# A change to a kernel

A Trainium2 kernel in raw Bass. Each change is traced through the code before it is run; then its result is given, and at the end why.

## The inputs

From the reference program:

~~~python
D_MODEL = 1024
BATCH = 1
SEQ = 256
DEPTH = 1
N_BRANCH = 4
BRANCH_W = D_MODEL // 4
HEAD_DIM = 64
POOL_WINDOWS = (2, 4, 8, 16)
POOL_GROUP = BRANCH_W // len(POOL_WINDOWS)
FOX_HEADS = BRANCH_W // HEAD_DIM
DSA_HEADS = BRANCH_W // HEAD_DIM
IDX_HEADS = 4
IDX_DIM = 64
DSA_TOPK = 256
CONV_W = 31
CONV_CH = BRANCH_W
N_GROUPS = 4
EXPERTS_PER_GROUP = 4
N_EXPERTS = N_GROUPS * EXPERTS_PER_GROUP
TOP_K_INNER = 2
D_FF_EXPERT = D_MODEL // 2
Q_BLOCK = 128
LN_EPS = 1e-5
NEG_INF = -1e30
DEEPNORM_ALPHA = (2.0 * DEPTH) ** 0.25
DEEPNORM_BETA = (8.0 * DEPTH) ** -0.25
SPLIT_SIZES = (
    BRANCH_W,
    FOX_HEADS * HEAD_DIM,
    FOX_HEADS * HEAD_DIM,
    FOX_HEADS * HEAD_DIM,
    FOX_HEADS,
    DSA_HEADS * HEAD_DIM,
    HEAD_DIM,
    HEAD_DIM,
    IDX_HEADS * IDX_DIM,
    IDX_DIM,
    IDX_HEADS,
    2 * CONV_CH,
    N_BRANCH * D_MODEL,
)
P_TOTAL = sum(SPLIT_SIZES)
kernel_name = "hybrid_pool_fox_dsa_conv_hmoe_deepnorm"
def setup_inputs(seed: int = 0) -> dict:
    key = jax.random.key(seed)
    ks = jax.random.split(key, 32)
    L, D = DEPTH, D_MODEL
    f32 = jnp.float32
    nrm = lambda k, shape, s: (jax.random.normal(k, shape, f32) * s)
    return {
        "x": nrm(ks[0], (BATCH, SEQ, D), 1.0),
        "ln_in_g": 1.0 + nrm(ks[1], (D,), 0.05),
        "ln_in_b": nrm(ks[2], (D,), 0.05),
        "w_in": nrm(ks[3], (L, D, P_TOTAL), D ** -0.5),
        "b_forget": 3.0 + nrm(ks[4], (L, FOX_HEADS), 0.5),
        "b_gate": nrm(ks[5], (L, N_BRANCH * D), 0.1),
        "pool_w": nrm(ks[6], (L, len(POOL_WINDOWS), POOL_GROUP, POOL_GROUP), POOL_GROUP ** -0.5),
        "pool_scale": 1.0 + nrm(ks[7], (L, BRANCH_W), 0.1),
        "conv_dw": nrm(ks[8], (L, CONV_W, CONV_CH), CONV_W ** -0.5),
        "conv_b": nrm(ks[9], (L, CONV_CH), 0.02),
        "conv_ln_g": 1.0 + nrm(ks[10], (L, CONV_CH), 0.05),
        "conv_ln_b": nrm(ks[11], (L, CONV_CH), 0.05),
        "w_branch": nrm(ks[12], (L, N_BRANCH, BRANCH_W, D), BRANCH_W ** -0.5),
        "w_out": nrm(ks[13], (L, D, D), D ** -0.5 * DEEPNORM_BETA),
        "ln1_g": 1.0 + nrm(ks[14], (L, D), 0.05),
        "ln1_b": nrm(ks[15], (L, D), 0.05),
        "router_g": nrm(ks[16], (L, D, N_GROUPS), D ** -0.5),
        "router_g_b": nrm(ks[17], (L, N_GROUPS), 0.01),
        "router_e": nrm(ks[18], (L, D, N_EXPERTS), D ** -0.5),
        "router_e_b": nrm(ks[19], (L, N_EXPERTS), 0.01),
        "expert_w_gate": nrm(ks[20], (L, N_EXPERTS, D, D_FF_EXPERT), D ** -0.5),
        "expert_w_up": nrm(ks[21], (L, N_EXPERTS, D, D_FF_EXPERT), D ** -0.5),
        "expert_w_down": nrm(ks[22], (L, N_EXPERTS, D_FF_EXPERT, D), D_FF_EXPERT ** -0.5 * DEEPNORM_BETA),
        "ln2_g": 1.0 + nrm(ks[23], (L, D), 0.05),
        "ln2_b": nrm(ks[24], (L, D), 0.05),
    }
def setup_inputs(seed=0):
    import zlib
    import numpy as np
    out = dict(_drawn_inputs(seed))
    spreads = {}
    factors = {'b_forget': 37.096,
     'b_gate': 3.403,
     'conv_b': 5.38,
     'conv_ln_g': 3.383,
     'conv_ln_b': 5.323,
     'router_g_b': 24.32,
     'router_e_b': 24.201}
    for name, (base, spread) in spreads.items():
        noise = np.random.default_rng([zlib.crc32(name.encode()), seed]).standard_normal(out[name].shape)
        drawn = base * np.exp(spread * noise) if base else spread * noise
        out[name] = __import__('jax').numpy.asarray(drawn.astype(out[name].dtype))
    for name, factor in factors.items():
        out[name] = (out[name] * factor).astype(out[name].dtype)
    return out
~~~

## The kernel

This version passes the check below. Parts that the changes do not touch are left out, as marked.

~~~python
import concourse.bass as bass
from concourse import mybir
from contextlib import ExitStack
def hybrid_trunk_kernel(nc: bass.Bass, a: dict, out: bass.AP):
    F32 = mybir.dt.float32
    I32 = mybir.dt.int32
    ALU = mybir.AluOpType
    ACT = mybir.ActivationFunctionType
    AX = mybir.AxisListType
    P = 128
    T, D = a["x"].shape[1], a["x"].shape[2]
    TB = T // P
    KC = D // P
    HALF = 512
    BW = D // 4
    DH = 64
    NH = BW // DH
# ... lines 18 to 40 left out
    sizes = dict(pool=BW, fq=BW, fk=BW, fv=BW, ff=NH, dq=BW, dk=DH, dv=DH, iq=BW, ik=DH, iw=NH,
                 conv=2 * BW, gate=NB * D)
# ... lines 43 to 54 left out
    vec_src, ROW, at = [], {}, 0
    for name, src in (("ln_in_g", a["ln_in_g"].rearrange("(c p) -> c p", p=P)),
                      ("ln_in_b", a["ln_in_b"].rearrange("(c p) -> c p", p=P)),
# ... lines 58 to 64 left out
        ROW[name] = at
        vec_src.append((at, src))
        at += src.shape[0]
    NROW = at
    NIN = 2 * KC
    ctx = ExitStack()
    with ctx:
        def sb(name, shape, dt=F32):
            return ctx.enter_context(nc.sbuf_tensor(name, shape, dt))
        def sem(name):
            return ctx.enter_context(nc.semaphore(name))
# ... lines 76 to 98 left out
        hT = sb("hT", [P, KC, T])
        lnp = sb("lnp", [P, 2, D])
        work = sb("work", [P, TB, D])
        ln1p = sb("ln1p", [P, 2, D])
        hn = sb("hn", [P, TB, D])
        vrows = early(0, [P], NROW)
        NGATE = NB * KC
        grows = early(0, [P], NGATE)
        vcol = sb("vcol", [P, NROW + NGATE])
# ... lines 108 to 126 left out
        fv = early(1, [TB, BW])
        misc = sb("misc", [P, TB, DH + 2 * NH])
        wflat = work[:, :, :].rearrange("p a n -> p (a n)")
# ... lines 130 to 135 left out
        convT = hT[:, 2 * (NB - 1):2 * NB, :]
# ... lines 137 to 144 left out
        logit = [lflat[:, 2 * T:D].rearrange("p (h k) -> p h k", h=NH), early(3, [NH, T])]
        alibi = lflat[:, D:2 * D].rearrange("p (h k) -> p h k", h=NH)
# ... lines 147 to 149 left out
        mv = sb("mv", [P, TB, 6])
# ... lines 151 to 169 left out
        yhi = moe_rounded(D)
        ylo = moe_rounded(D)
# ... lines 172 to 175 left out
        h1lo = rounded[RING + 2][:, 0:TB * D].rearrange("p (t n) -> p t n", t=TB)
        h1hi = rounded[RING + 2][:, TB * D:2 * TB * D].rearrange("p (t n) -> p t n", t=TB)
        def by_rows(t):
            return work[:, t, :].rearrange("p (j q i) -> p j i q", i=4, q=P)
# ... lines 180 to 182 left out
        npass_i = sb("npass_i", [P, 1], I32)
        acc = hn
        bank = ctx.enter_context(nc.psum_tensor("bank", [P, 8, HALF], F32))
        def pair_bank(i):
            return bank[:, i:i + 2, :].rearrange("p a (j k) -> p (a j) k", j=2)
        s_x = [sem(f"x_loaded{t}") for t in range(TB)]
        s_vin = sem("ln_in_rows_loaded")
        s_vr = sem("other_vector_rows_loaded")
        s_bf = sem("forget_bias_loaded")
        s_small = sem("small_params_loaded")
        s_slot = [sem(f"slot{i}_loaded") for i in range(RING)]
        s_lnp = sem("ln_params_loaded")
        s_brlo = sem("branch_split")
        s_wbhi = sem("w_branch_quarter_rounded")
        s_wblo = [sem(f"w_branch{i}_quarter_rest_rounded") for i in range(2)]
        s_wohi = sem("w_out_quarter_rounded")
        s_wolo = sem("w_out_quarter_rest_rounded")
        s_mTlo = sem("merged_rest_rounded")
        s_const = sem("constants_built")
        s_ppad = sem("pool_rows_padded")
        s_idf = sem("identity_built")
        s_vT = sem("vector_rows_turned")
# ... lines 205 to 210 stand in the diff
        s_hTd = sem("hT_by_vector")
        s_hn = sem("hn_ready")
        UNITS = ["iq", "ikdk", "misc", "dq", "fq", "fk", "fv", "pool", "convb", "conva"]
        s_unit = sem("unit_projected")
        s_uout = {u: sem(f"{u}_out_of_psum") for u in UNITS}
        s_gate = sem("gate_projected")
        s_hThi = sem("hT_rounded")
        s_hTlo = sem("hT_rest_rounded")
        s_hi = sem("gate_quarter_rounded")
        s_lo = sem("gate_quarter_rest_rounded")
        s_whi = {u: sem(f"{u}_weights_quarter_rounded") for u in ("s_fox", "s_val", "s_conv")}
        s_wlo = {u: sem(f"{u}_weights_quarter_rest_rounded") for u in ("s_fox", "s_val", "s_conv")}
        s_gout = sem("gate_out_of_psum")
        s_gsig = [sem("first_half_gate_sigmoid_done"), sem("second_half_gate_sigmoid_done")]
        s_idx = sem("indexer_scores_in_psum")
        s_rel = sem("indexer_relu_done")
        s_relu_used = sem("indexer_relu_used")
        s_sel = sem("selection_done")
        s_ls = sem("log_sigmoid_steps")
        s_lsa = sem("log_sigmoid_by_scalar")
        s_lsb = sem("log_sigmoid_spread")
        s_cum = sem("cumulated_in_psum")
# ... lines 233 to 257 left out
        s_z1 = sem("layer1_normalised")
        s_zT = sem("layer1_turned")
# ... lines 260 to 335 left out
        IDXC, DSAC = BW + 2 * DH, BW + DH + 2 * NH
# ... lines 337 to 356 left out
        def _(sp):
            for t in range(TB):
                sp.dma_start(work[:, t, :], x_v[:, t, :]).then_inc(s_x[t], 16)
            d = slot("s_idx", IDXC)
            n = BW + DH
# ... lines 362 to 369 left out
            sp.dma_start(slot("s_fox"), w_in[:, :, col["fq"]:col["fq"] + 2 * BW]).then_inc(s_slot[2], 16)
            v = slot("s_val")
            sp.dma_start(v[:, :, 0:BW], w_in[:, :, col["pool"]:col["pool"] + BW]).then_inc(s_slot[3], 16)
            sp.dma_start(v[:, :, BW:2 * BW], w_in[:, :, col["fv"]:col["fv"] + BW]).then_inc(s_slot[3], 16)
            sp.dma_start(slot("s_conv"), w_in[:, :, col["conv"]:col["conv"] + 2 * BW])\
                .then_inc(s_slot[4], 16)
            for t in range(8):
                dq, n = divmod(t, NB)
                slot_free(sp, f"g{t}")
                c = col["gate"] + n * D + dq * HALF
# ... lines 380 to 403 left out
            def load_pairs(body, half, first):
                for n in range(first, BODY * 6):
# ... lines 406 to 420 left out
            sp.dma_start(out_v[:, 0, 0:HALF], work[:, 0, 0:HALF]).then_inc(s_out, 16)
            sp.wait_ge(s_fin, 3)
            sp.dma_start(out_v[:, 1, 0:HALF], work[:, 1, 0:HALF]).then_inc(s_out, 16)
            sp.wait_ge(s_out, 16 * 4)
        @block.gpsimd
        def _(pool):
# ... lines 427 to 445 left out
            link(pool.iota(disti[:, :], [[1, T]], base=1, channel_multiplier=0))
            for g, w in enumerate(WINDOWS):
                r = slice(DH * (g % 2), DH * (g % 2) + DH)
                link(pool.tensor_scalar(rcnt[r, g // 2, 0:PADP], disti[r, 0:PADP], float(w), None, ALU.min))
                link(pool.memset(rcnt[r, g // 2, PADP:T], 1.0 / w))
            link(pool.iota(disti[:, 0:CAP], [[1, CAP]], base=0, channel_multiplier=0))
            link(pool.tensor_copy(slot_no[:, :], disti[:, 0:CAP]))
            link(pool.iota(disti[:, 0:NG], [[-1, NG]], base=NG, channel_multiplier=0))
            link(pool.tensor_copy(desc4[:, :], disti[:, 0:NG]))
            pool.memset(hpad[:, :, 0:PADC], 0.0).then_inc(s_const, 1)
            def affine(t, dst, lnp, done):
                link(pool.tensor_tensor(dst[:, t, :], work[:, t, :], lnp[:, 0, :], ALU.mult))
                pool.tensor_tensor(dst[:, t, :], dst[:, t, :], lnp[:, 1, :], ALU.add).then_inc(done, 1)
            pw = a["pool_w"][0]
            for g in range(4):
                pool.dma_start(poolw[DH * (g % 2):DH * (g % 2) + DH, g // 2, :], pw[g]).then_inc(s_small, 16)
            pool.dma_start(rbias[:, 0:NG], a["router_g_b"][0].partition_broadcast(P)).then_inc(s_small, 16)
            pool.dma_start(rbias[:, NG:NG + NE], a["router_e_b"][0].partition_broadcast(P)).then_inc(s_small, 16)
            pool.dma_start(rw[:, :, 0:NG], a["router_g"][0].rearrange("(k p) n -> p k n", p=P)).then_inc(s_small, 16)
            pool.dma_start(rw[:, :, NG:NG + NE], a["router_e"][0].rearrange("(k p) n -> p k n", p=P))\
                .then_inc(s_small, 16)
            pool.wait_ge(s_lnp, 32)
# ... lines 468 to 474 stand in the diff
            pool.memset(pooled[1][:, :, 0:PADP], 0.0).then_inc(s_ppad, 1)
            for name in ("s_val", "s_conv"):
                for q in range(4):
                    c = slice(q * QUARTER, (q + 1) * QUARTER)
                    pool.wait_ge(s_whi[name], q + 1)
                    pool.tensor_tensor(rounded[SLOT[name]][:, c], ring[:, SLOT[name], c],
# ... lines 481 to 487 stand in the diff
            pool.memset(moe_r[:, moe_at[0] - 2 * D:moe_at[0]].bitcast(F32), 0.0).then_inc(m_ylo, 2)
        @block.scalar
        def _(act):
            nln = [0]
            def root(t):
                nln[0] += 1
# ... lines 494 to 500 stand in the diff
                                          bank[:, bk + 2 * t + k0 // (KC // 2), c * P:(c + 1) * P],
                                          ACT.Identity, bias=vcol[:, ROW[bias] + k:ROW[bias] + k + 1],
                                          scale=vcol[:, ROW[gain] + k:ROW[gain] + k + 1])
                last.then_inc(done, 1)
            for r, src in vec_src[:2]:
# ... lines 506 to 515 stand in the diff
            unit_bank = {u: 2 + i % 2 for i, u in enumerate(UNITS)}
            def unit(name):
                act.wait_ge(s_unit, UNITS.index(name) + 1)
                return bank[:, unit_bank[name], :].rearrange("p (c t) -> p c t", c=2)
            def relu(b):
                act.wait_ge(s_idx, b + 1)
                if b:
                    act.wait_ge(s_relu_used, b)
                n = (b + 1) * P
                act.activation(rel[:, :, 0:n], pair_bank(4)[:, :, 0:n], ACT.Relu).then_inc(s_rel, 1)
            u = unit("iq")
            act.activation(iqT[:, :, :], u, ACT.Copy).then_inc(s_uout["iq"], 1)
            u = unit("ikdk")
            for src, dst in ((slice(0, DH), ikT), (slice(DH, P), dkT)):
                for half in (slice(0, DH), slice(DH, P)):
# ... lines 531 to 537 stand in the diff
                    act.wait_ge(s_unit, used)
                loaded(act, name)
                for q in range(4):
                    c = slice(q * QUARTER, (q + 1) * QUARTER)
                    act.activation(rounded[ROUNDED_AT[name]][:, c], ring[:, SLOT[name], c], ACT.Copy)\
                        .then_inc(s_whi[name], 1)
            unit_rounded("s_fox")
            u = unit("misc")
            act.activation(misc[:, :, :], u[:, :, 0:DH + 2 * NH], ACT.Copy).then_inc(s_uout["misc"], 1)
            relu(0)
            act.wait_ge(s_ls, 1)
            act.activation(fs[:, 2], fs[:, 1], ACT.Exp, scale=-1.0).then_inc(s_lsa, 1)
            u = unit("dq")
            act.activation(dqT[:, :, :], u, ACT.Copy, scale=SCALE).then_inc(s_uout["dq"], 1)
            act.wait_ge(s_ls, 2)
            act.activation(fs[:, 4], fs[:, 3], ACT.Ln).then_inc(s_lsa, 1)
            relu(1)
            unit_rounded("s_val", 4)
            def tile_rounded(t):
                if t < 2:
                    act.wait_ge(s_unit, (8, 10)[t])
                else:
                    act.wait_ge(s_gate, 2 * (t - 1))
# ... lines 561 to 566 left out
            act.activation(fqT[:, :, :], u, ACT.Copy, scale=SCALE).then_inc(s_uout["fq"], 1)
# ... lines 568 to 572 left out
            def exps(i):
# ... lines 574 to 576 left out
                for hh in range(NH):
                    last = act.activation(logit[b][:, hh, 0:n], logit[b][:, hh, 0:n], ACT.Exp,
                                          bias=smx[:, i // TB, b, 0, hh:hh + 1],
# ... lines 580 to 582 left out
            def turned(kc):
# ... lines 584 to 595 left out
            def gate_out(t, b):
# ... lines 597 to 600 left out
                for c in (2 * b, 2 * b + 1):
                    r = NROW + n * KC + dq * 4 + c
                    last = act.activation(gated(4 * dq + c)[:, n, :], bank[:, b, c % 2 * T:(c % 2 + 1) * T],
                                          ACT.Sigmoid if dq else ACT.Identity, bias=vcol[:, r:r + 1])
# ... lines 605 to 620 left out
            turned(0)
            tile_rounded(2)
            gate_out(1, 0)
            turned(0)
            gate_out(1, 1)
            turned(1)
# ... lines 627 to 633 left out
            turned(0)
# ... lines 635 to 639 left out
            turned(0)
            tile_rounded(6)
            gate_out(5, 0)
            turned(1)
# ... lines 644 to 647 left out
            for q in range(2):
                r = slice(DH * q, DH * q + DH)
                for j in range(2):
                    c = ROW["pool_scale"] + j
                    last = act.activation(poolT[r, j, :], bank[r, 2 + q, j * T:(j + 1) * T],
                                          ACT.Copy, scale=vcol[r, c:c + 1])
# ... lines 654 to 673 left out
            for c in range(2):
                last = act.activation(convT[:, c, :], bank[:, 7, c * T:(c + 1) * T], ACT.Silu,
                                      bias=vcol[:, ROW["conv_ln_b"] + c:ROW["conv_ln_b"] + c + 1],
                                      scale=vcol[:, ROW["conv_ln_g"] + c:ROW["conv_ln_g"] + c + 1])
# ... lines 678 to 700 left out
            turned_rows(0, s_zT, 0, "ln1_g", "ln1_b", s_h1Ta)
            root(1)
            turned_rows(0, s_zT, 0, "ln1_g", "ln1_b", s_h1Ta, KC // 2)
            turned_rows(1, s_zT, 0, "ln1_g", "ln1_b", s_h1Ta)
# ... lines 705 to 707 left out
            for t in range(TB):
                act.activation(acc[:, t, :], work[:, t, :], ACT.Copy, scale=ALPHA).then_inc(m_acc, 1)
# ... lines 710 to 720 left out
            with act.Fori(0, act.snap(npass * (PAIRS // BODY))) as body:
                for j in range(BODY):
# ... lines 723 to 727 left out
                    act.wait_ge(m_g, it + 1)
                    act.activation(silu_g[:, :], bank[:, 0, :], ACT.Silu).then_inc(m_silu, 1)
                    act.wait_ge(m_hT, it + 1)
                    act.activation(hexT[:, :], bank[:, 4, :], ACT.Copy).then_inc(m_hTo, 1)
                    act.wait_ge(m_y0, it + 1)
                    act.activation(yhi[:, 0:HALF], bank[:, 5, :], ACT.Copy).then_inc(m_yhi, 1)
                    if j % 2:
                        act.wait_ge(m_xg, group * 4 + 5)
                        gathered(0).then_inc(m_xga, 1)
                    act.wait_ge(m_y, it + 1)
                    act.activation(yhi[:, HALF:D], bank[:, 6, :], ACT.Copy).then_inc(m_yhi, 1)
            root(0)
            root(1)
            for t in range(TB):
                act.wait_ge(s_fin, 2 * t + 2)
                act.dma_start(out_v[:, t, HALF:D], work[:, t, HALF:D]).then_inc(s_out, 16)
        @block.tensor
        def _(pe):
            def stay_warm(bk, n):
                for _ in range(n):
                    pe.transpose(bank[:, bk, 0:P], ident[:, :], ident[:, :])
            pe.wait_ge(s_idf, 1)
# ... lines 750 to 765 stand in the diff
                if i >= 2:
# ... lines 767 to 779 stand in the diff
                for t in range(TB):
                    for k in range(KC):
                        last = pe.matmul(o[:, t, 0:width], hT[:, k, t * P:(t + 1) * P],
                                         w[:, k, c0:c0 + width], start=(k == 0), stop=(k == KC - 1))
                last.then_inc(s_unit, 1)
            PRODUCTS = ((0, 0), (0, 1), (1, 0))
            def weight_parts(name):
                return [rounded_slot(ROUNDED_AT[name]), rounded_slot(SLOT[name])]
            def by_channel_parts(w, c0, rest=None):
                o = start_unit()
                for c in range(BW // P):
                    for k in range(KC):
                        if rest and c == 0 and k % 2 == 0:
                            pe.wait_ge(rest, k // 2 + 1)
                        for hpart, wpart in PRODUCTS:
                            last = pe.matmul(o[:, c, :], w[wpart][:, k, c0 + c * P:c0 + (c + 1) * P],
                                             hT_part[hpart][:, k, :], start=(k == 0 and hpart == wpart),
                                             stop=(k == KC - 1 and hpart == 1))
                last.then_inc(s_unit, 1)
            def by_token_parts(w, c0, rest):
                o = start_unit()
                for t in range(TB):
                    for k in range(KC):
                        if t == 0 and k % 2 == 0:
                            pe.wait_ge(rest, k // 2 + 1)
                        for hpart, wpart in PRODUCTS:
                            last = pe.matmul(o[:, t, :], hT_part[hpart][:, k, t * P:(t + 1) * P],
                                             w[wpart][:, k, c0:c0 + BW], start=(k == 0 and hpart == wpart),
                                             stop=(k == KC - 1 and hpart == 1))
                last.then_inc(s_unit, 1)
            def scores(qT, kT, shared, b, done):
                n = (b + 1) * P
                o = pair_bank(4)
                for j in range(2):
                    for par in range(2):
                        r = slice(DH * par, DH * par + DH)
                        k = kT[r, 0:n] if shared else kT[r, j, 0:n]
# ... lines 817 to 828 stand in the diff
            by_token(w, BW, DH + 2 * NH)
            pe.wait_ge(s_uout["iq"], 1)
            pe.wait_ge(s_uout["ikdk"], 1)
            scores(iqT, ikT, True, 0, s_idx)
            by_channel(w, 0, BW)
            pe.wait_ge(s_rel, 1)
            scores(iqT, ikT, True, 1, s_idx)
            pe.wait_ge(s_hTlo, 1)
            w = weight_parts("s_fox")
            by_channel_parts(w, 0, s_wlo["s_fox"])
            by_channel_parts(w, BW)
            pe.wait_ge(s_vr, 16 * (len(vec_src) - 1))
            pe.transpose(bank[:, 7, 0:NROW], vrows[:, :], ident[0:NROW, 0:NROW])
            pe.transpose(bank[:, 7, NROW:NROW + NGATE], grows[:, :], ident[0:NGATE, 0:NGATE]).then_inc(s_vT, 1)
            pe.wait_ge(s_lsb, 2)
            pe.wait_ge(s_const, 1)
            o = pair_bank(0)
            for hh in range(NH):
                h = 2 * (hh % 2) + hh // 2
                pe.matmul(o[:, hh, :], lsb[:, 0, h, :], tri[:, P:P + T], start=True, stop=False)
                pe.matmul(o[:, hh, :], lsb[:, 1, h, :], tri[:, 0:T], start=False, stop=True)
            pe.matmul(bank[:, 6, 0:NH], tri[:, P:2 * P], fs[:, 5, 0, :], start=True, stop=True)
            pe.matmul(bank[:, 6, NH:2 * NH], tri[:, 2 * P:3 * P], fs[:, 5, 0, :], start=True, stop=False)
# ... lines 852 to 854 left out
            by_token_parts(w, BW, s_wlo["s_val"])
# ... lines 856 to 863 left out
            by_channel_parts(w, BW, s_wlo["s_conv"])
# ... lines 865 to 990 left out
                            last = pe.matmul(o, w[wpart][:, 2 * n + kc, c % 4 * P:(c % 4 + 1) * P],
                                             br_part[bpart][:, n, kc, :], start=(kc == 0 and bpart == wpart),
                                             stop=(kc == 1 and wpart == 1))
                last.then_inc(s_up, 1)
            def out_part(c, t):
                for j in range(2):
                    w = [rounded_slot(i) for i in WO_PART[j]]
                    pe.wait_ge(s_mTlo, c + 1)
                    pe.wait_ge(s_wolo, c // 2 * 2 + j + 1)
                    for mpart, wpart in PRODUCTS:
                        last = pe.matmul(bank[:, 4 + 2 * t + j, :], merged_part(c, mpart)[:, t * P:(t + 1) * P],
                                         w[wpart][:, c, :], start=(c == 0 and mpart == wpart),
                                         stop=(c == KC - 1 and mpart == 1))
                    if c == KC - 1:
                        last.then_inc(s_o, 1)
                if (c, t) == (3, 1):
                    last.then_inc(s_ohalf, 1)
            for c in range(KC):
                up(c)
            for c in range(4):
                for t in range(TB):
                    out_part(c, t)
# ... lines 1013 to 1019 stand in the diff
                    pe.wait_ge(s_h1Td, 1)
                for k in range(KC):
                    last = pe.matmul(bank[0:NG + NE, 4 + t, 0:P], rw[:, k, :], hT[:, k, t * P:(t + 1) * P],
                                     start=(k == 0), stop=(k == KC - 1))
                last.then_inc(s_rtT, 1)
            for t in range(TB):
                pe.wait_ge(s_rtTo, t + 1)
                last = pe.transpose(bank[:, 6, t * 32:t * 32 + NG + NE], lgT[0:NG + NE, t * P:(t + 1) * P],
                                    ident[0:NG + NE, 0:NG + NE])
            last.then_inc(s_rt, 1)
            stay_warm(7, 24)
            pe.wait_ge(s_mask, 1)
            mask = rt[:, 12, :, :]
            o = bank[:, 1, 0:TB * NE]
            pe.matmul(o[:, 0:TB * NE], tri[:, P:2 * P], mask.rearrange("p t e -> p (t e)"),
                      start=True, stop=False)
            pe.matmul(o[:, NE:2 * NE], tri[:, 2 * P:3 * P], mask[:, 0, :], start=False, stop=True)\
                .then_inc(s_rank, 1)
            pe.matmul(bank[:, 7, 0:NE], tri[:, 2 * P:3 * P], mask[:, 0, :], start=True, stop=False)
            pe.matmul(bank[:, 7, 0:NE], tri[:, 2 * P:3 * P], mask[:, 1, :], start=False, stop=True)\
                .then_inc(s_tot, 1)
            def gather(b):
                for k in (2 * b, 2 * b + 1):
# ... lines 1043 to 1063 left out
            with pe.Fori(0, pe.snap(npass * (PAIRS // BODY))) as body:
                for j in range(BODY):
# ... lines 1066 to 1116 left out
                    def down(half, part):
                        w = weights(4 + part)
                        for f in (2 * part, 2 * part + 1):
                            for e in range(2):
                                last = pe.matmul(bank[CAP * e:CAP * e + CAP, 5 + half, :],
                                                 hexT[:, f * P + CAP * e:f * P + CAP * e + CAP],
                                                 w[:, e, f % 2 * D + half * HALF:f % 2 * D + (half + 1) * HALF],
# ... lines 1124 to 1143 left out
        def _(dve):
            n = [0]
            def chain(ins):
                n[0] += 1
                ins.then_inc(s_dch, 1)
                return n[0]
            def link(ins):
                dve.wait_ge(s_dch, chain(ins))
            nln = [0]
            def half_stats(t, src, i):
                link(dve.bn_stats(stats[:, t, i, :], src))
            def row_var(t, parts):
                link(dve.bn_aggr(mv[:, t, 0:2], stats[:, t, 0:parts, :]))
                dve.tensor_scalar(mv[:, t, 2:3], mv[:, t, 1:2], EPS, None, ALU.add).then_inc(s_var, 1)
            def row_stats(t, src, width):
                parts = (width + HALF - 1) // HALF
                for i in range(parts):
                    w = width // parts
                    last = dve.bn_stats(stats[:, t, i, :], src[:, i * w:(i + 1) * w])
                link(last)
                row_var(t, parts)
            def inverse_std(t):
                nln[0] += 1
                dve.wait_ge(s_std, nln[0])
# ... lines 1168 to 1184 stand in the diff
                                             bank[:, bk + 2 * t + 1, c * P:(c + 1) * P],
# ... lines 1186 to 1193 stand in the diff
                c = slice(q * QUARTER, (q + 1) * QUARTER)
                dve.wait_ge(s_whi["s_fox"], q + 1)
                dve.tensor_tensor(rounded[SLOT["s_fox"]][:, c], ring[:, SLOT["s_fox"], c],
                                  rounded[ROUNDED_AT["s_fox"]][:, c], ALU.subtract)\
                    .then_inc(s_wlo["s_fox"], 1)
            dve.wait_ge(s_uout["misc"], 1)
            dve.wait_ge(s_bf, 16)
            link(dve.tensor_tensor(fs[:, 0], misc[:, :, DH + NH:DH + 2 * NH],
                                   bforget[:, :].unsqueeze(1).broadcast_to([P, TB, NH]), ALU.add))
            link(dve.tensor_scalar(fs[:, 1], fs[:, 0], -1.0, None, ALU.mult))
            dve.tensor_tensor(fs[:, 1], fs[:, 0], fs[:, 1], ALU.max).then_inc(s_ls, 1)
            dve.wait_ge(s_lsa, 1)
            dve.tensor_scalar(fs[:, 3], fs[:, 2], 1.0, None, ALU.add).then_inc(s_ls, 1)
            def index_score(b):
                m = (b + 1) * P
                dve.wait_ge(s_rel, b + 1)
                for h in range(NH):
                    hh = 2 * (h % 2) + h // 2
                    w = misc[:, b, DH + h:DH + h + 1]
                    if h == 0:
                        ins = dve.tensor_scalar(score[b][:, :], rel[:, hh, 0:m], w, None, ALU.mult)
                    else:
                        ins = dve.scalar_tensor_tensor(out=score[b][:, :], in0=rel[:, hh, 0:m], scalar=w,
                                                       in1=score[b][:, :], op0=ALU.mult, op1=ALU.add)
                    link(ins)
                dve.tensor_tensor(score[b][:, :], score[b][:, :], causal[:, T - m:T], ALU.add)\
                    .then_inc(s_relu_used, 1)
                dve.wait_ge(s_relu_used, b + 1)
            def select(b):
# ... lines 1223 to 1226 left out
                link(dve.tensor_scalar(s, s, TAKEN / 2, NEG, ALU.is_gt, ALU.mult))
                link(dve.tensor_tensor(s, s, causal[:, T - (b + 1) * P:T], ALU.add))
# ... lines 1229 to 1245 left out
            dve.tensor_copy(vcol[:, NIN:NROW + NGATE], bank[:, 7, NIN:NROW + NGATE]).then_inc(s_vcol, 1)
            dve.wait_ge(s_cum, 1)
            dve.tensor_copy(cq[:, :, :], bank[:, 6, 0:TB * NH].rearrange("p (t h) -> p t h", t=TB))
            dve.scalar_tensor_tensor(out=fbias0[:, :, :], in0=pair_bank(0)[:, :, 0:P], scalar=-1.0,
                                     in1=causal[:, P:T].unsqueeze(1).broadcast_to([P, NH, P]),
                                     op0=ALU.mult, op1=ALU.add)
            dve.scalar_tensor_tensor(out=fbias1[:, :, :], in0=pair_bank(0), scalar=-1.0,
                                     in1=causal[:, :].unsqueeze(1).broadcast_to([P, NH, T]),
                                     op0=ALU.mult, op1=ALU.add).then_inc(s_cumo, 1)
# ... lines 1255 to 1259 left out
            def probs(i):
# ... lines 1261 to 1264 left out
                for hh in range(NH):
                    last = dve.tensor_scalar(logit[b][:, hh, :], logit[b][:, hh, :], s[:, 2, hh:hh + 1],
                                             None, ALU.mult)
                last.then_inc(s_prob, 1)
            def fox(b):
# ... lines 1270 to 1272 left out
                for hh in range(NH):
                    h = 2 * (hh % 2) + hh // 2
                    last = dve.scalar_tensor_tensor(out=logit[b][:, hh, :], in0=pair_bank(4)[:, hh, 0:m],
                                                    scalar=cq[:, b, h:h + 1], in1=fb[:, hh, :],
                                                    op0=ALU.add, op1=ALU.add)
                link(last)
                negmax(b)
            def dsa(b):
                m = (b + 1) * P
                for hh in range(NH):
                    h = 2 * (hh % 2) + hh // 2
                    last = dve.scalar_tensor_tensor(out=alibi[:, hh, 0:m], in0=dist[:, T - m:T],
                                                    scalar=-SLOPES[h], in1=score[b][:, :],
                                                    op0=ALU.mult, op1=ALU.add)
# ... lines 1287 to 1289 left out
                link(dve.tensor_tensor(logit[b][:, :, :], pair_bank(4)[:, :, 0:m], alibi[:, :, 0:m], ALU.add))
                negmax(TB + b)
            done = [0, 0]
            def tap(taps):
                for j in taps:
                    for c in range(2):
                        w = vcol[:, ROW["conv_dw"] + 2 * j + c:ROW["conv_dw"] + 2 * j + c + 1]
                        src = hpad[:, c, j:j + T]
                        if j == 0:
                            b = ROW["conv_b"] + c
                            ins = dve.tensor_scalar(convy[:, c, :], src, w, vcol[:, b:b + 1], ALU.mult, ALU.add)
                        else:
                            dve.wait_ge(s_dch, done[c])
                            ins = dve.scalar_tensor_tensor(out=convy[:, c, :], in0=src, scalar=w,
                                                           in1=convy[:, c, :], op0=ALU.mult, op1=ALU.add)
                        if j == CONV_W - 1 and c == 1:
                            ins.then_inc(s_conv, 1)
                        else:
                            done[c] = chain(ins)
# ... lines 1309 to 1321 left out
            dve.tensor_tensor(hpad[:, :, PADC:PADC + T], bank[:, 3, :].rearrange("p (c t) -> p c t", c=2),
                              glu[:, :, :], ALU.mult).then_inc(s_uout["conva"], 1)
# ... lines 1324 to 1346 left out
            for g, w in enumerate(WINDOWS):
                dst = pooled[g % 2]
                j0 = g // 2
                link(dve.tensor_tensor(dst[:, j0:2, PADP:], src[:, j0:2, PADP:],
                                       src[:, j0:2, PADP - w // 2:PADP + T - w // 2], ALU.add))
                r = slice(DH * (g % 2), DH * (g % 2) + DH)
                link(dve.tensor_tensor(pmean[r, g // 2, :], dst[r, g // 2, PADP:], rcnt[r, g // 2, :], ALU.mult))
# ... lines 1354 to 1364 left out
            for t in range(TB):
                row_stats(t, bank[:, 6, t * T:(t + 1) * T], BW)
            for t in range(TB):
                inverse_std(t)
            for t in range(TB):
                last = normalise(t, bank[:, 6, t * T:(t + 1) * T], glu[:, t, :])
# ... lines 1371 to 1389 left out
            for c in range(KC):
# ... lines 1391 to 1395 left out
                dve.tensor_tensor(g, bank[:, at:at + 2, :].rearrange("p a (n t) -> p (a n) t", n=2), g,
                                  ALU.mult).then_inc(s_mixp, 1)
# ... lines 1398 to 1400 left out
                link(dve.tensor_tensor(g[:, 0:2], g[:, 0:2], g[:, 2:4], ALU.add))
                dve.tensor_tensor(g[:, 0], g[:, 0], g[:, 1], ALU.add).then_inc(s_mix, 1)
# ... lines 1403 to 1411 left out
            def residual(t, j):
                dve.wait_ge(s_o, 2 * t + j + 1)
                c = slice(j * HALF, (j + 1) * HALF)
                link(dve.scalar_tensor_tensor(out=work[:, t, c], in0=hn[:, t, c], scalar=ALPHA,
                                              in1=bank[:, 4 + 2 * t + j, :], op0=ALU.mult, op1=ALU.add))
            for t in range(TB):
                for j in range(2):
                    residual(t, j)
                    half_stats(t, work[:, t, j * HALF:(j + 1) * HALF], j)
                row_var(t, 2)
                inverse_std(t)
                normalise(t, work[:, t, :], work[:, t, :]).then_inc(s_z1, 1)
            turned_rows(1, s_zT, 0, "ln1_g", "ln1_b", s_h1Td)
# ... lines 1425 to 1435 left out
            link(dve.tensor_tensor(lg, bank[:, 6, 0:TB * 32].rearrange("p (t n) -> p t n", t=TB)[:, :, 0:NG + NE],
                                   rbias[:, :].unsqueeze(1).broadcast_to([P, TB, NG + NE]), ALU.add))
# ... lines 1438 to 1441 left out
            def first_max(v, val, hot, s):
                link(dve.tensor_reduce(val, v, AX.X, ALU.max))
                link(dve.tensor_tensor(s, v, val.unsqueeze(2).broadcast_to([P, rows, EPG]), ALU.is_equal))
                link(dve.tensor_tensor(s, s, order, ALU.mult))
# ... lines 1446 to 1454 left out
            link(dve.scalar_tensor_tensor(out=v2, in0=hot1, scalar=TAKEN, in1=v1, op0=ALU.mult, op1=ALU.add))
# ... lines 1456 to 1458 left out
            link(dve.tensor_tensor(chosen, hot1, hot2, ALU.add))
            dve.tensor_tensor(R[12].rearrange("p t (g j) -> p t g j", g=NG), hotg4, by_group(chosen),
                              ALU.mult).then_inc(s_mask, 1)
# ... lines 1462 to 1468 left out
            link(dve.tensor_tensor(R[14], ranks, R[12], ALU.mult))
# ... lines 1470 to 1479 left out
            def pass_ranks(q):
                for t in range(TB):
                    last = dve.tensor_scalar(rankp[:, q * GROUPS:(q + 1) * GROUPS, t, :],
                                             R[14][:, t].rearrange("p (i e) -> p i e", e=4),
                                             -1.0 - CAP * q, None, ALU.add)
# ... lines 1485 to 1493 left out
            link(dve.tensor_reduce(npass_f[:, PASSES:PASSES + 1], npass_f[:, 0:PASSES], AX.X, ALU.add))
# ... lines 1495 to 1497 left out
            link(dve.tensor_reduce(R[10][:, :, 0], R[8][:, :, 0:NG], AX.X, ALU.add))
            link(dve.tensor_scalar(R[10][:, :, 1:NR], e2, 1.0, None, ALU.add))
            link(dve.reciprocal(R[10][:, :, 0:NR], R[10][:, :, 0:NR]))
            link(dve.tensor_tensor(R[9][:, :, 0:NG], R[10][:, :, 1:NR],
                                   R[10][:, :, 0:1].broadcast_to([P, TB, NG]), ALU.mult))
            link(dve.tensor_tensor(R[9][:, :, NG:2 * NG], R[9][:, :, 0:NG], e2, ALU.mult))
            for hot, c in ((hot1, 0), (hot2, NG)):
                link(dve.tensor_tensor(by_group(hot), by_group(hot), R[9][:, :, c:c + NG].unsqueeze(3)
                                       .broadcast_to([P, TB, NG, EPG]), ALU.mult))
            link(dve.tensor_tensor(by_group(hot1), by_group(hot1), by_group(hot2), ALU.add))
            link(dve.tensor_tensor(R[13].rearrange("p t (g j) -> p t g j", g=NG), hotg4, by_group(hot1),
                                   ALU.mult))
# ... lines 1510 to 1525 left out
            def merged(i):
                half, t = divmod(i, 2)
                o = acc[:, t, half * HALF:(half + 1) * HALF]
                return dve.tensor_tensor(o, o, bank[:, MERGED_IN[i], :], ALU.add)
            dve.wait_ge(s_np, 1)
            npass = dve.value_load(npass_i[0:1, 0:1], min_val=1, max_val=PASSES)
            with dve.Fori(0, dve.snap(npass * (PAIRS // BODY))) as body:
                for j in range(BODY):
# ... lines 1534 to 1547 left out
                    dve.scalar_tensor_tensor(out=hexp[:, :], in0=silu_g[:, :], scalar=wslot[:, 0:1],
                                             in1=bank[:, 1, :], op0=ALU.mult, op1=ALU.mult).then_inc(m_h, 1)
# ... lines 1550 to 1573 left out
            def scaled(t, c):
                link(dve.scalar_tensor_tensor(out=work[:, t, c], in0=acc[:, t, c], scalar=mv[:, t, 0:1],
                                              in1=ln1p[:, 0, c], op0=ALU.subtract, op1=ALU.mult))
                dve.scalar_tensor_tensor(out=work[:, t, c], in0=work[:, t, c], scalar=mv[:, t, 4:5],
                                         in1=ln1p[:, 1, c], op0=ALU.mult, op1=ALU.add).then_inc(s_fin, 1)
            for t in range(TB):
                inverse_std(t)
                scaled(t, slice(0, HALF))
                scaled(t, slice(HALF, D))
_INS = ["x", "ln_in_g", "ln_in_b", "w_in", "b_forget", "b_gate", "pool_w", "pool_scale", "conv_dw", "conv_b",
# ... lines 1584 to 1602 left out
~~~

## The check

Each version is built for the chip and then run in the instruction-level simulator with its race detector on. The run must end, and the outputs must be finite and agree with the reference within bounds. A version can fail by a data race, a semaphore race, a deadlock, NaN or inf, wrong values, a read of memory that it has not written, or a refusal by the build. The simulator fills memory that was never written with NaN and refuses most reads of bytes that still belong to an earlier tile. The race detector takes semaphore waits and drains, with what follows from them, as order. Queue order serves between TensorE's matmuls and transposes, except in the row-tile case below; on another engine it does not order a compute instruction's write after an earlier compute instruction's read, whatever the distance. It also counts as data races, when nothing orders them, two engines on one PSUM bank and 32-partition quadrant, reads included; two matmuls from different row tiles of one tiling mode into one bank and quadrant; and two Pool instructions in which different Q7 cores both read or both write the same 16 partitions, the cores being counted from each operand's start partition. A wait on an engine's compute instruction covers its earlier compute instructions. Most reads of SBUF or PSUM bytes last written under another tensor's name are refused, padding included.

## Change 1, to the kernel above

~~~diff
--- before.py
+++ after.py
@@ -205,6 +205,7 @@
         s_vcol = sem("vector_columns_ready")
         s_var = sem("row_variance_ready")
         s_std = sem("row_std_ready")
+        s_shift = sem("first_rows_shift_ready")
         s_z = sem("x_normalised")
         s_xT = sem("x_turned")
         s_hTa = sem("hT_by_scalar")
@@ -468,7 +469,7 @@
             for t in range(TB):
                 pool.wait_ge(s_z, t + 1)
                 affine(t, hn, lnp, s_hn)
-            pool.wait_ge(s_xT, TB)
+            pool.wait_ge(s_xT, 2 * TB)
             pool.wait_ge(s_hn, TB)
             pool.memset(poolv[:, :, 0:PADP], 0.0)
             pool.memset(pooled[0][:, :, 0:PADP], 0.0)
@@ -481,7 +482,7 @@
                                        rounded[ROUNDED_AT[name]][:, c], ALU.subtract).then_inc(s_wlo[name], 1)
             pool.wait_ge(s_lnp, 64)
             for t in range(TB):
-                pool.wait_ge(s_zT, t + 1)
+                pool.wait_ge(s_zT, 2 * t + 2)
                 affine(t, work, ln1p, s_h1)
             pool.wait_ge(m_disp, 1)
             pool.memset(comb[:, 1, :].bitcast(F32), 0.0).then_inc(m_zero, 1)
@@ -494,7 +495,7 @@
                 act.wait_ge(s_var, nln[0])
                 act.activation(mv[:, t, 3:4], mv[:, t, 2:3], ACT.Sqrt).then_inc(s_std, 1)
             def turned_rows(t, turned, bk, gain, bias, done, k0=0):
-                act.wait_ge(turned, t + 1)
+                act.wait_ge(turned, 2 * t + 2)
                 for k in range(k0, k0 + KC // 2):
                     c = k - k0
                     last = act.activation(hT[:, k, t * P:(t + 1) * P],
@@ -506,10 +507,17 @@
                 act.dma_start(vrows[r:r + src.shape[0], :], src).then_inc(s_vin, 16)
             act.dma_start(bforget[:, :], a["b_forget"][0].partition_broadcast(P)).then_inc(s_bf, 16)
             root(0)
+            act.wait_ge(s_shift, 1)
+            act.activation(work[:, 0, :], work[:, 0, :], ACT.Identity, bias=mv[:, 0, 5:6], scale=mv[:, 0, 4:5])\
+                .then_inc(s_z, 1)
             root(1)
             act.wait_ge(s_vcol, 1)
             for t in range(TB):
-                turned_rows(t, s_xT, 0, "ln_in_g", "ln_in_b", s_hTa)
+                act.wait_ge(s_xT, 2 * t + 1)
+                for k in range(KC // 2):
+                    act.activation(hT[:, k, t * P:(t + 1) * P], bank[:, 5 * t, k * P:(k + 1) * P], ACT.Identity,
+                                   bias=vcol[:, ROW["ln_in_b"] + k:ROW["ln_in_b"] + k + 1],
+                                   scale=vcol[:, ROW["ln_in_g"] + k:ROW["ln_in_g"] + k + 1]).then_inc(s_hTa, 1)
             loaded(act, "s_idx")
             act.dma_start(lnp[:, 0, :], a["ln_in_g"].partition_broadcast(P)).then_inc(s_lnp, 16)
             act.dma_start(lnp[:, 1, :], a["ln_in_b"].partition_broadcast(P)).then_inc(s_lnp, 16)
@@ -531,7 +539,7 @@
                     last = act.activation(dst[half, :], u[src, 0, :], ACT.Copy)
             last.then_inc(s_uout["ikdk"], 1)
             act.wait_ge(s_unit, 2)
-            act.wait_ge(s_hTd, TB)
+            act.wait_ge(s_hTd, TB * KC // 2)
             act.activation(hT_part[0], hT[:, :, :], ACT.Copy).then_inc(s_hThi, 1)
             def unit_rounded(name, used=None):
                 if used:
@@ -750,16 +758,17 @@
             stay_warm(7, 22)
             pe.wait_ge(s_vin, 32)
             pe.transpose(bank[:, 4, 0:NIN], vrows[0:NIN, :], ident[0:NIN, 0:NIN]).then_inc(s_vT, 1)
-            def turn_rows(ready, bk, done):
+            def turn_rows(ready, apart, done):
                 for t in range(TB):
                     pe.wait_ge(ready, t + 1)
                     for k in range(KC):
                         c = k % (KC // 2)
-                        last = pe.transpose(bank[:, bk + 2 * t + k // (KC // 2), c * P:(c + 1) * P],
+                        last = pe.transpose(bank[:, apart * t + k // (KC // 2), c * P:(c + 1) * P],
                                             work[:, t, k * P:(k + 1) * P], ident[:, :])
-                    last.then_inc(done, 1)
-            stay_warm(7, 18)
-            turn_rows(s_z, 0, s_xT)
+                        if c == KC // 2 - 1:
+                            last.then_inc(done, 1)
+            stay_warm(7, 10)
+            turn_rows(s_z, 5, s_xT)
             nunit = [0]
             def start_unit():
                 i = nunit[0]
@@ -767,13 +776,16 @@
                     pe.wait_ge(s_uout[UNITS[i - 2]], 1)
                 nunit[0] += 1
                 return bank[:, 2 + i % 2, :].rearrange("p (c t) -> p c t", c=2)
-            def by_channel(w, c0, width):
+            def by_channel(w, c0, width, first=False):
                 o = start_unit()
                 m = min(P, width)
                 for c in range((width + P - 1) // P):
-                    for k in range(KC):
+                    for i in range(KC):
+                        k = i // 2 + KC // 2 * (i % 2)
+                        if first and c == 0:
+                            pe.wait_ge(s_hTd if i % 2 else s_hTa, KC // 2 + i // 2 + 1)
                         last = pe.matmul(o[0:m, c, :], w[:, k, c0 + c * P:c0 + c * P + m], hT[:, k, :],
-                                         start=(k == 0), stop=(k == KC - 1))
+                                         start=(i == 0), stop=(i == KC - 1))
                 last.then_inc(s_unit, 1)
             def by_token(w, c0, width):
                 o = start_unit()
@@ -817,12 +829,9 @@
                         last = pe.matmul(o[:, 2 * par + j, 0:n], qT[r, j, b * P:(b + 1) * P], k,
                                          start=True, stop=True)
                 last.then_inc(done, 1)
-            stay_warm(7, 20)
-            pe.wait_ge(s_hTa, TB)
-            pe.wait_ge(s_hTd, TB)
             loaded(pe, "s_idx")
             w = slot("s_idx", IDXC)
-            by_channel(w, 0, BW)
+            by_channel(w, 0, BW, True)
             by_channel(w, BW, 2 * DH)
             loaded(pe, "s_dsa")
             w = slot("s_dsa", DSAC)
@@ -1013,7 +1022,7 @@
             for t in range(TB):
                 for c in range(4, KC):
                     out_part(c, t)
-            turn_rows(s_z1, 0, s_zT)
+            turn_rows(s_z1, 2, s_zT)
             for t in range(TB):
                 pe.wait_ge(s_h1Ta, t + 2)
                 if t:
@@ -1168,17 +1177,28 @@
                 link(dve.reciprocal(mv[:, t, 4:5], mv[:, t, 3:4]))
             def normalise(t, src, dst):
                 return dve.tensor_scalar(dst, src, mv[:, t, 0:1], mv[:, t, 4:5], ALU.subtract, ALU.mult)
-            for t in range(TB):
-                dve.wait_ge(s_x[t], 16)
-                row_stats(t, work[:, t, :], D)
-            for t in range(TB):
-                inverse_std(t)
-                normalise(t, work[:, t, :], work[:, t, :]).then_inc(s_z, 1)
+            dve.wait_ge(s_x[0], 16)
+            row_stats(0, work[:, 0, :], D)
+            inverse_std(0)
+            dve.scalar_tensor_tensor(out=mv[:, 0, 5:6], in0=mv[:, 0, 0:1], scalar=-1.0, in1=mv[:, 0, 4:5],
+                                     op0=ALU.mult, op1=ALU.mult).then_inc(s_shift, 1)
+            dve.wait_ge(s_x[1], 16)
+            row_stats(1, work[:, 1, :], D)
             dve.wait_ge(s_vT, 1)
             dve.tensor_copy(vcol[:, 0:NIN], bank[:, 4, 0:NIN]).then_inc(s_vcol, 1)
+            inverse_std(1)
+            normalise(1, work[:, 1, :], work[:, 1, :]).then_inc(s_z, 1)
             dve.wait_ge(s_vcol, 1)
+            for t in range(TB):
+                dve.wait_ge(s_xT, 2 * t + 2)
+                for k in range(KC // 2, KC):
+                    c = k - KC // 2
+                    dve.tensor_scalar(hT[:, k, t * P:(t + 1) * P], bank[:, 5 * t + 1, c * P:(c + 1) * P],
+                                      vcol[:, ROW["ln_in_g"] + k:ROW["ln_in_g"] + k + 1],
+                                      vcol[:, ROW["ln_in_b"] + k:ROW["ln_in_b"] + k + 1], ALU.mult, ALU.add)\
+                        .then_inc(s_hTd, 1)
             def turned_rows(t, turned, bk, gain, bias, done):
-                dve.wait_ge(turned, t + 1)
+                dve.wait_ge(turned, 2 * t + 2)
                 for k in range(KC // 2, KC):
                     c = k - KC // 2
                     last = dve.tensor_scalar(hT[:, k, t * P:(t + 1) * P],
@@ -1186,8 +1206,6 @@
                                              vcol[:, ROW[gain] + k:ROW[gain] + k + 1],
                                              vcol[:, ROW[bias] + k:ROW[bias] + k + 1], ALU.mult, ALU.add)
                 last.then_inc(done, 1)
-            for t in range(TB):
-                turned_rows(t, s_xT, 0, "ln_in_g", "ln_in_b", s_hTd)
             dve.wait_ge(s_hThi, 1)
             dve.tensor_tensor(hT_part[1], hT[:, :, :], hT_part[0], ALU.subtract).then_inc(s_hTlo, 1)
             for q in range(4):
~~~

### Trace

1. The hunks, in order.
- New semaphore `s_shift`.
- Pool waits `s_xT` at `2 * TB` = 4, and `s_zT` at `2 * t + 2`.
- ACT `turned_rows` waits `2 * t + 2`.
- ACT normalises row block 0 in place in `work[:, 0, :]`, using `mv[:, 0, 4:5]` and `mv[:, 0, 5:6]`, and increments `s_z`.
- ACT turns x from banks 0 and 5 with one `s_hTa` increment per k.
- ACT's `s_hTd` wait becomes `TB * KC // 2`.
- `turn_rows` takes `apart` and increments `done` per bank; the warm-up shrinks to 10.
- `by_channel` interleaves k and waits per chunk when `first`.
- The warm-up of 20 and the whole-count waits on `s_hTa`, `s_hTd` go.
- Layer 1 calls `turn_rows(s_z1, 2, s_zT)`.
- DVE does stats 0, shift, stats 1, vcol copy, normalise 1, then turns from banks 1 and 6 with one `s_hTd` increment per k.

2. Constants: P=128, T=256, TB=2, D=1024, KC=8, KC//2=4. `mv` is `[P, TB, 6]`, so column 5 exists.

3. Does the ACT normalisation read finished data? DVE waits `s_x[0]`, and `row_stats(0)` links the last `bn_stats` and the `bn_aggr` and increments `s_var` to 1. ACT's `root(0)` takes that and raises `s_std` to 1. `inverse_std(0)` waits 1 and links the reciprocal into column 4. Then `scalar_tensor_tensor` writes (mean · -1) · rstd into column 5 and increments `s_shift`. ACT waits `s_shift` 1, which covers the earlier DVE instructions: the stats reads of `work[:, 0, :]` are over, the load has landed, and columns 4 and 5 are written. The value is rstd·x − mean·rstd, the normalised row. Per-partition scale and bias are operands the Trainium skill allows for ACTIVATE. It closes at `act.wait_ge(s_shift, 1)`.

4. `s_z` now has two incrementing engines: ACT for row 0, DVE for row 1. Can PE's `pe.wait_ge(ready, 1)` be met by DVE's increment first, with row 0 unfinished? DVE's `normalise(1, ...)` stands after `inverse_std(1)`, which waits `s_std` >= 2. The second `s_std` increment is from `root(1)`, which ACT issues after the activation that increments `s_z`. A wait on an engine's compute instruction covers its earlier compute instructions, so the ACT increment precedes DVE's. Value 1 always means row 0, value 2 both. The same holds for Pool's `pool.wait_ge(s_z, t + 1)`. The suspected semaphore race is closed by `root(1)` standing after the activation.

5. Could the startup wait in a ring? DVE needs `s_std` 1, then publishes the shift and `s_var` 2 before it waits `s_vT`. ACT needs `s_var` 1, `s_shift` 1, `s_var` 2, then `s_vcol` 1. PE needs `s_idf`, `s_vin` 32 (DMAs that ACT issues before `root(0)`), gives `s_vT`, then waits `s_z`. DVE copies vcol after `s_vT`, then waits `s_std` 2, already reachable. No cycle.

6. PSUM banks in the first turn. `apart` = 5: t=0 writes bank 0 (k 0..3) and bank 1 (k 4..7); t=1 writes banks 5 and 6. `s_xT` goes 1, 2, 3, 4. ACT waits `2 * t + 1` = 1, 3 and reads banks 0, 5. DVE waits 2, 4 and reads banks 1, 6. While ACT reads bank 0, PE writes 1, then 5, then 6. While DVE reads bank 1, PE writes 5, 6. Each reader's bank is finished by its own count. Bank 4, holding the vector columns, is skipped, and DVE's copy from it needs no guard against these writes. Each transposed column range is c·128, four per bank, filling 512 columns, so no unwritten byte is read.

7. `vcol` before use: ACT waits `s_vcol` 1, DVE waits it too before its loop. The later copy writes `vcol[:, NIN:...]`, other columns.

8. The per-chunk waits on PE. i=0: k=0, `s_hTa` >= 5; i=1: k=4, `s_hTd` >= 5; i=2: k=1, `s_hTa` 6; i=6: k=3, `s_hTa` 8; i=7: k=7, `s_hTd` 8. ACT's counts 1..4 are t=0, k 0..3; 5..8 are t=1. Count 5+k thus means both token blocks of chunk k, so `hT[:, k, :]` is whole. DVE's count is 5+(k−4) likewise. The eight k are each visited once; `start` is at i=0 and `stop` at i=7. For c=1 all counts are already 8.

9. The removed waits protected other things too: by the end of c=0 PE has seen `s_hTa` 8 and `s_hTd` 8, so every later PE unit is covered. Unit 0 writes bank 2 and unit 1 bank 3, which the first turn no longer uses, so writing bank 2 while ACT still reads bank 5 or DVE bank 6 collides with neither. Banks 4 and 5 are written next by `scores(iqT, ikT, True, 0, s_idx)`, after both totals of 8, hence after ACT's bank 5 reads and DVE's bank 4 copy. Bank 6 and bank 0 come later still.

10. ACT copies `hT` into `hT_part[0]`: its own writes need more than queue order. It waits `s_unit` 2, which PE gives after `s_hTa` 8, and `s_hTd` at `2 * 8 // 2` = 8, the exact total. DVE's subtraction follows `s_hThi`, so it has ACT's writes through the wait and its own through ACT's wait on `s_hTd`.

11. Pool: `s_xT` 4 is the total, so PE's reads of `work` end before the memsets, as the former count of TB meant.

12. Layer 1: `apart` = 2 gives banks 0,1 and 2,3, matching `bk + 2 * t + ...` with bk=0. `s_zT` runs 1..4; ACT and DVE wait 2 or 4, Pool 2 then 4, each meaning both banks of t are turned. ACT reads banks 0, 1 while PE writes 2, 3. Printed waiters are all converted; any waiter in left-out lines cannot be checked.

13. `mv` reuse: the next DVE writes to `mv[:, 0, ...]` come with the convolution's stats, long after `s_std` 2 covered ACT's reads of columns 4 and 5. The numerical change is only rounding in row 0 and in the first units' summation order.

14. Weighing: no fault was found. The riskiest new access is PE's transpose of row 0 behind the two-engine `s_z`, closed by `inverse_std(1)` waiting for `root(1)`, which ACT issues after its `s_z` increment. The remaining doubt is the left-out lines. The forecast is that the version passes.

Verdict before the run: it passes the check (chance of passing: 90 in 100).

### Result

The version passed the check. It also gave the right result on a Trainium2 chip.

## Why change 1 passed

A near version failed with a data race:

~~~text
PsumBankConflict: PSUM bank conflict (core 0): PE WRITE(bank) and the earlier Activation READ(bank) both use PSUM bank 2, partitions 0-31, and nothing orders them: the earlier instruction is Activation instruction #14 and engine PE is only synchronized with Activation instructions through #11.
Prior Instruction I-555 : ACT Activation out=[dt.float32@hT_set+896:[[2048, 128], [1, 128]]] in=[dt.float32@bank_set+1408:[[4096, 128], [1, 128]], dt.float32@vcol_set+11:[[134, 128], [1, 1]], dt.float32@vcol_set+3:[[134, 128], [1, 1]], 0] func=ActivationFunctionType.Identity  update:S[hT_by_scalar]++1
[cut]
~~~

From that version to this one (the hunks that bear on the fault; 2 others are left out):

~~~diff
--- before.py
+++ after.py
@@ -516,5 +516,5 @@
                 act.wait_ge(s_xT, 2 * t + 1)
                 for k in range(KC // 2):
-                    act.activation(hT[:, k, t * P:(t + 1) * P], bank[:, 2 * t, k * P:(k + 1) * P], ACT.Identity,
+                    act.activation(hT[:, k, t * P:(t + 1) * P], bank[:, 5 * t, k * P:(k + 1) * P], ACT.Identity,
                                    bias=vcol[:, ROW["ln_in_b"] + k:ROW["ln_in_b"] + k + 1],
                                    scale=vcol[:, ROW["ln_in_g"] + k:ROW["ln_in_g"] + k + 1]).then_inc(s_hTa, 1)
@@ -759,15 +759,15 @@
             pe.wait_ge(s_vin, 32)
             pe.transpose(bank[:, 4, 0:NIN], vrows[0:NIN, :], ident[0:NIN, 0:NIN]).then_inc(s_vT, 1)
-            def turn_rows(ready, bk, done):
+            def turn_rows(ready, apart, done):
                 for t in range(TB):
                     pe.wait_ge(ready, t + 1)
                     for k in range(KC):
                         c = k % (KC // 2)
-                        last = pe.transpose(bank[:, bk + 2 * t + k // (KC // 2), c * P:(c + 1) * P],
+                        last = pe.transpose(bank[:, apart * t + k // (KC // 2), c * P:(c + 1) * P],
                                             work[:, t, k * P:(k + 1) * P], ident[:, :])
                         if c == KC // 2 - 1:
                             last.then_inc(done, 1)
             stay_warm(7, 10)
-            turn_rows(s_z, 0, s_xT)
+            turn_rows(s_z, 5, s_xT)
             nunit = [0]
             def start_unit():
~~~

The riskiest place is the per-chunk wait in `by_channel`. With `first`, the first matmul passes once `s_hTa` is 5, meaning ACT has finished only k=0 of t=1. PE then writes unit 0 into bank 2, from `bank[:, 2 + i % 2, :]`; `start_unit` guards only from `i >= 2`. ACT may still be reading for k=1 to 3 of t=1, so those reads must be in another bank.

`turn_rows(s_z, 5, s_xT)` and ACT's `bank[:, 5 * t, ...]` put them in bank 5. Bank 5 is next written by `scores`, after all eight counts.

The near version read `bank[:, 2 * t, ...]`, which is bank 2 at t=1. Its message agrees: `bank_set+1408` is 1024+384, bank 2, k=3; `hT_set+896` is 3·256+128, the t=1 half of k=3. The k=3 read is ACT #14 and the four reads of t=1 follow one another, so #11, through which PE was synchronized, is the k=0 read that count 5 covers.

The deciding rule, two engines on one bank and quadrant unordered, reads included, stands in the check's text, in the message and in the Trainium skill's PSUM page. The old code was protected by the removed `pe.wait_ge(s_hTa, TB)`.

The trace in hindsight. The forecast was right. Step 9 decided it: it names unit 0's bank 2, says the first turn no longer uses it, and sets that against ACT's remaining bank 5 reads; step 8 supplies the counts 5 to 8 that make the overlap possible. 

The closing step ranks the two-engine `s_z` as the riskiest access; the near run shows the bank placement was the place that broke. The `s_z` order still holds by `root(1)`.

The pass settles the doubts on the left-out lines that steps 12 and 14 leave open, and step 11's memsets, whose buffers' placement is not printed. Step 13's claim on the next `mv` writes also leans on lines left out.

To carry over. When a whole-count wait is split into per-chunk waits, check which PSUM bank the first released matmul writes against the bank that the evacuating engine still reads for later chunks. The per-chunk count orders only the chunks it has counted.
